# A change to a kernel

A Trainium2 kernel in raw Bass. Each change is traced through the code before it is run; then its result is given, and at the end why.

## The inputs

From the reference program:

~~~python
D_MODEL = 2048
BATCH = 1
SEQ = 256
DEPTH = 1
DEC_BATCH = 8
DEC_SEQ = 1
PAST_LEN = 1024
PAGE_SIZE = 128
N_HEADS = 8
HEAD_DIM = 64
V_DIM = 2 * HEAD_DIM
ATTN_QK = N_HEADS * 2 * HEAD_DIM
ATTN_WIDTH = N_HEADS * V_DIM
D_CONV = 1024
CONV_WIDTH = 3
D_FF = 5632
ROPE_THETA = 500000.0
ROT_DIM = HEAD_DIM // 4
Q_BLOCK = 128
LN_EPS = 1e-5
NEG_INF = -1e30
DEEPNORM_ALPHA = (2.0 * DEPTH) ** 0.25
DEEPNORM_BETA = (8.0 * DEPTH) ** -0.25
SPLIT_SIZES = (ATTN_QK, ATTN_QK, ATTN_WIDTH, D_CONV, D_CONV, D_CONV, D_MODEL, D_MODEL)
SPLIT_OFFSETS = [int(o) for o in np.cumsum(SPLIT_SIZES)[:-1]]
D_IN = int(sum(SPLIT_SIZES))
kernel_name = 'hybrid_diffattn_shortconv_macaron_deepnorm_step'
_drawn_inputs = setup_inputs
def setup_inputs(seed: int = 0) -> dict:
    key = jax.random.key(seed)
    ks = jax.random.split(key, 24)
    n_pages = PAST_LEN // PAGE_SIZE
    n_used = DEC_BATCH * n_pages
    n_pool = n_used + (n_used + 3) // 4
    def nrm(k, shape, scale):
        return jax.random.normal(k, shape, jnp.float32) * scale
    return {
        'x_prompt': nrm(ks[0], (BATCH, SEQ, D_MODEL), 1.0),
        'x_sample': nrm(ks[1], (DEC_BATCH, DEC_SEQ, D_MODEL), 1.0),
        'cache_k': nrm(ks[2], (DEPTH, n_pool, PAGE_SIZE, N_HEADS, V_DIM), 1.0),
        'cache_v': nrm(ks[3], (DEPTH, n_pool, PAGE_SIZE, N_HEADS, V_DIM), 1.0),
        'state_conv': nrm(ks[4], (DEPTH, DEC_BATCH, CONV_WIDTH - 1, D_CONV), 1.0),
        'page_table': jax.random.permutation(ks[5], n_pool)[:n_used].reshape(DEC_BATCH, n_pages).astype(jnp.int32),
        'ln_g': 1.0 + nrm(ks[6], (DEPTH, 3, D_MODEL), 0.02),
        'ln_b': nrm(ks[7], (DEPTH, 3, D_MODEL), 0.02),
        'ffn1_w_gate': nrm(ks[8], (DEPTH, D_MODEL, D_FF), D_MODEL ** -0.5),
        'ffn1_w_up': nrm(ks[9], (DEPTH, D_MODEL, D_FF), D_MODEL ** -0.5),
        'ffn1_w_down': nrm(ks[10], (DEPTH, D_FF, D_MODEL), D_FF ** -0.5 * DEEPNORM_BETA),
        'w_in': nrm(ks[11], (DEPTH, D_MODEL, D_IN), D_MODEL ** -0.5),
        'conv_w': nrm(ks[12], (DEPTH, CONV_WIDTH, D_CONV), CONV_WIDTH ** -0.5),
        'lambda_q1': nrm(ks[13], (DEPTH, HEAD_DIM), 0.1),
        'lambda_k1': nrm(ks[14], (DEPTH, HEAD_DIM), 0.1),
        'lambda_q2': nrm(ks[15], (DEPTH, HEAD_DIM), 0.1),
        'lambda_k2': nrm(ks[16], (DEPTH, HEAD_DIM), 0.1),
        'subln_g': 1.0 + nrm(ks[17], (DEPTH, V_DIM), 0.02),
        'w_attn_out': nrm(ks[18], (DEPTH, ATTN_WIDTH, D_MODEL), ATTN_WIDTH ** -0.5 * DEEPNORM_BETA),
        'w_conv_out': nrm(ks[19], (DEPTH, D_CONV, D_MODEL), D_CONV ** -0.5 * DEEPNORM_BETA),
        'w_o': nrm(ks[20], (DEPTH, D_MODEL, D_MODEL), D_MODEL ** -0.5 * DEEPNORM_BETA),
        'ffn2_w_gate': nrm(ks[21], (DEPTH, D_MODEL, D_FF), D_MODEL ** -0.5),
        'ffn2_w_up': nrm(ks[22], (DEPTH, D_MODEL, D_FF), D_MODEL ** -0.5),
        'ffn2_w_down': nrm(ks[23], (DEPTH, D_FF, D_MODEL), D_FF ** -0.5 * DEEPNORM_BETA),
    }
def setup_inputs(seed=0):
    import zlib
    import numpy as np
    out = dict(_drawn_inputs(seed))
    spreads = {}
    factors = {'lambda_q1': 7.841, 'lambda_k1': 8.0, 'lambda_q2': 7.725, 'lambda_k2': 8.0, 'subln_g': 8.0}
    for name, (base, spread) in spreads.items():
        noise = np.random.default_rng([zlib.crc32(name.encode()), seed]).standard_normal(out[name].shape)
        drawn = base * np.exp(spread * noise) if base else spread * noise
        out[name] = __import__('jax').numpy.asarray(drawn.astype(out[name].dtype))
    for name, factor in factors.items():
        out[name] = (out[name] * factor).astype(out[name].dtype)
    return out
~~~

## The kernel

This version passes the check below. Parts that the changes do not touch are left out, as marked.

~~~python
from contextlib import ExitStack, contextmanager
import numpy as np
import concourse.bass as bass
from concourse import mybir
ALU = mybir.AluOpType
ACT = mybir.ActivationFunctionType
F32 = mybir.dt.float32
F32R = mybir.dt.float32r
I32 = mybir.dt.int32
AX = mybir.AxisListType.X
P = 128
D = 2048
T = 256
B = 8
N = T + B
F = 5632
HEADS, HD, VD = 8, 64, 128
DC = 1024
PAGE, PAGES = 128, 8
DT, FT, AT = D // P, F // P, DC // P
KC, MC = 2, 4
RING = 4
LEAD = 3
WC = MC * P
ALPHA = 2.0 ** 0.25
LN_EPS = 1e-5
LAMBDA_INIT = 0.8 - 0.6
SCALE = HD ** -0.5
NEG = -1e30
ROT = 8
SLOTS = PAGES + 1
PT = 2
class Count:
    def __init__(self, n=0):
        self.n, self.term = n, 0
    def __call__(self, ahead=0):
        return self.term + (self.n + ahead)
    def add(self, by=1):
        self.n += by
        return self()
@contextmanager
def loop(eng, times, *steps):
    with eng.Fori(0, times) as i:
        starts = [c.n for c, _ in steps]
        for c, s in steps:
            c.term = i * s
        yield i
        for (c, s), n in zip(steps, starts):
            assert c.n == n + s, (c.n, n, s)
    for (c, s), n in zip(steps, starts):
        c.term, c.n = 0, n + times * s
class Progress:
    def __init__(self):
        self.split = Count()
        self.landed = [Count() for _ in range(RING)]
        self.tiles = Count()
        self.chunks = Count(RING)
        self.out = [Count(MC), Count(MC)]
    def steps(self, chunks):
        return ((self.split, 2 * chunks), *((slot, 16 * 2 * chunks // RING) for slot in self.landed),
                (self.tiles, 2 * (MC - 1)), (self.chunks, 2 * chunks), (self.out[0], MC), (self.out[1], MC))
    def skip_panel(self, banks, chunks):
        self.tiles.add(MC - 1)
        self.chunks.add(chunks)
        self.out[banks].add(MC)
def program(nc, a, out):
    with ExitStack() as ctx:
        def sem(name):
            return ctx.enter_context(nc.semaphore(name))
        top = nc.sbuf_base
        end = nc.sbuf_usable_end
        def at(name, shape, dt=F32, offset=None):
            nonlocal top
            size = int(np.prod(shape[1:])) * 4
            if offset is None:
                top = -(-top // 32) * 32
                offset, top = top, top + size
            assert offset + size <= end, (name, offset, size, end)
            return nc.alloc_sbuf_tensor_at(name, shape, dt, offset=offset)
        TILE = N * 4
# ... lines 81 to 85 left out
        w_raw = at("w_raw", [P, RING, KC, WC])
        w_hi = at("w_hi", [P, RING, KC, WC], F32R)
        w_lo = at("w_lo", [P, RING, KC, WC], F32R)
        ident = at("ident", [P, P])
        ones = at("ones", [P, P])
# ... lines 91 to 100 left out
        page_ids = at("page_ids", [1, B * PAGES], I32)
# ... lines 102 to 113 left out
        k_ring = at("k_ring", [P, 2, DC])
        qb_at = (top + 31) // 32 * 32
        q_bcast = at("q_bcast", [P, B, DC])
        v_ring = at("v_ring", [P, 8, DC], F32, qb_at)
        m_hi = at("m_hi", [P, DT, N], F32R, qb_at)
        m_lo = at("m_lo", [P, DT, N], F32R, qb_at + DT * TILE)
        v_s = at("v_s", [B, DC])
# ... lines 121 to 139 left out
        sig = at("sig", [P, 2, DT, N])
# ... lines 141 to 146 left out
        yc_hi = at("yc_hi", [P, AT, N], F32R, c_at + AT * TILE)
        yc_lo = at("yc_lo", [P, AT, N], F32R, c_at + 2 * AT * TILE)
# ... lines 149 to 151 left out
        kr_at = qb_at - 2 * DC * 4
        s_max = at("s_max", [P, P], F32, kr_at)
        s_diag = at("s_diag", [P, P], F32, kr_at + 512)
        s_rec = at("s_rec", [P, P], F32, kr_at + 1024)
        s_attn = at("s_attn", [P, B, SLOTS, HEADS], F32, kr_at + 1536)
        s_attn2 = at("s_attn2", [P, B, SLOTS, HEADS], F32, kr_at + 4096)
        s_col = at("s_col", [P, 1], F32, kr_at + 7168)
        s_weights = at("s_weights", [P, 2, PAGES * HEADS], F32, kr_at + 7200)
        s_pv = at("s_pv", [P, B, HEADS], F32, kr_at + 7200 + 512)
        ps = ctx.enter_context(nc.psum_tensor("ps", [P, 8, 512], F32))
        const_in = sem("const_in")
        page_ids_in = sem("page_ids_in")
        x_in = sem("x_in")
        made = sem("made")
        w_landed = [sem(f"w_landed{i}") for i in range(RING)]
        w_hi_ready = sem("w_hi_ready")
        w_lo_ready = sem("w_lo_ready")
        w_used = sem("w_used")
        tile_done = sem("tile_done")
        out_of = [sem("out_of_banks0"), sem("out_of_banks1")]
# ... lines 172 to 194 left out
        qb_landed = sem("qb_landed")
        k_landed = [sem("k_landed0"), sem("k_landed1")]
        k_free = sem("k_free")
        v_landed = [sem(f"v_landed{i}") for i in range(PAGES)]
        v_used = sem("v_used")
        sc_done = sem("sc_done")
        sc_masked = sem("sc_masked")
        sc_max = sem("sc_max")
# ... lines 203 to 212 left out
        ss_max1 = sem("ss_max1")
        ss_turned = sem("ss_turned")
        ss_diag = sem("ss_diag")
        ss_bcast = sem("ss_bcast")
        ss_shift = sem("ss_shift")
        ss_exp = sem("ss_exp")
        ss_sums = sem("ss_sums")
        ss_den = sem("ss_den")
        ss_attn = sem("ss_attn")
        pv_weights = sem("pv_weights")
        pv_out = sem("pv_out")
        o_s_ready = sem("o_s_ready")
        o_square = sem("o_square")
        o_sumsq = sem("o_sumsq")
# ... lines 227 to 236 left out
        q_scratch = nc.dram_tensor("q_scratch", [B, DC], F32, kind="Internal").ap()
        block = ctx.enter_context(nc.Block())
        K_CH, H_CH, A_CH = DT // KC, FT // KC, AT // KC
        FFN_PAIRS = F // WC
        OUT_PAIRS = D // WC // 2
        C_PAIRS = 3 * DC // (2 * WC)
        G_PAIRS = 2 * D // (2 * WC)
        CONSTS, MADE = 16 * 7, 8
        @block.sync
        def _(sp):
            n = Count()
            pages = Count()
            def chunk(w, k0, col):
                sp.wait_ge(w_lo_ready, n.add())
                s = (n.n - 1) % RING
                src = w[k0 * P:(k0 + KC) * P, bass.ds(col, WC)].rearrange("(k p) n -> p k n", p=P)
                sp.dma_start(w_raw[:, s], src).then_inc(w_landed[s], 16)
            def ffn(gate, up, down):
                with loop(sp, FFN_PAIRS, (n, 2 * K_CH)) as i:
                    for w in (gate, up):
                        for c in range(K_CH):
                            chunk(w, KC * c, i * WC)
                out_proj(down, H_CH)
            def out_pair(w, chunks, i, part=slice(None)):
                for p, c in [(p, c) for p in range(2) for c in range(chunks)][part]:
                    chunk(w, KC * c, i * (2 * WC) + p * WC)
            def out_proj(w, chunks):
                with loop(sp, OUT_PAIRS, (n, 2 * chunks)) as i:
                    out_pair(w, chunks, i)
            def page(cache, t, dst):
                p = sp.value_load(page_ids[0:1, bass.ds(t, 1)], min_val=0, max_val=cache.shape[1] - 1)
                return sp.dma_start(dst, cache[0, bass.ds(p, 1)].rearrange("a k h e -> (a k) (h e)"))
            def w_in_pair(i, seq=None):
                for p in range(2):
                    for c in range(K_CH):
                        chunk(a["w_in"][0], KC * c, i * (2 * WC) + p * WC)
                        if seq is not None and c % 2 == 1:
                            j = (p * K_CH + c) // 2
                            sp.wait_ge(k_free, pages.add())
                            page(a["cache_k"], seq * PAGES + j, k_ring[:, j % 2]).then_inc(k_landed[j % 2], 16)
            sp.dma_start(y_norm[:, :, 0:T], a["x_prompt_t"].rearrange("(t p) n -> p t n", p=P)).then_inc(x_in, 16)
            sp.dma_start(y_norm[:, :, T:N], a["x_sample_t"].rearrange("(t p) n -> p t n", p=P)).then_inc(x_in, 16)
            sp.dma_start(page_ids[:], a["page_table"]).then_inc(page_ids_in, 16)
            ffn(a["ffn1_w_gate"][0], a["ffn1_w_up"][0], a["ffn1_w_down"][0])
            w_in_pair(0)
            sp.wait_ge(page_ids_in, 16)
            w_in_pair(1)
            sp.wait_ge(q_kept, 1)
            sp.dma_start(q_scratch, q_s[:]).then_inc(q_stored, 16)
            sp.wait_ge(q_stored, 16)
            for b in range(B):
                sp.dma_start(q_bcast[:, b], q_scratch[b:b + 1].broadcast_to([P, DC])).then_inc(qb_landed, 16)
            with loop(sp, B, (n, 2 * K_CH), (pages, PAGES)) as i:
                w_in_pair(i + 2, i)
            def v_pages(b):
                for j in range(PAGES):
                    sp.wait_ge(v_used, b * PAGES + (j + 1))
                    page(a["cache_v"], b * PAGES + j, v_ring[:, j]).then_inc(v_landed[j], 16)
            out_pair(a["w_conv_out"][0], A_CH, 0)
            sp.wait_ge(k_free, 2 + B * PAGES)
            v_pages(0)
            out_pair(a["w_conv_out"][0], A_CH, 1)
            out_pair(a["w_attn_out"][0], A_CH, 0, slice(0, RING))
            with loop(sp, B - 1) as i:
                v_pages(i + 1)
            out_pair(a["w_attn_out"][0], A_CH, 0, slice(RING, None))
            out_pair(a["w_attn_out"][0], A_CH, 1)
            out_proj(a["w_o"][0], K_CH)
            ffn(a["ffn2_w_gate"][0], a["ffn2_w_up"][0], a["ffn2_w_down"][0])
            sp.wait_ge(ln_out, 3)
            sp.dma_start(out["y_t"].rearrange("(t p) n -> p t n", p=P), y_norm[:]).then_inc(y_stored, 16)
            sp.wait_ge(y_stored, 16)
            sp.wait_ge(kv_stored, 16 * 4)
            sp.wait_ge(conv_stored, 16 * 2)
        @block.gpsimd
        def _(pool):
            nc.gpsimd.memset(ones[:], 1.0).then_inc(made, 1)
            nc.gpsimd.memset(ident[:], 0.0).then_inc(made, 1)
            nc.gpsimd.memset(mask[:], 0.0).then_inc(made, 1)
            nc.gpsimd.memset(eps[:, 0:1], LN_EPS / ALPHA ** 2).then_inc(made, 1)
            nc.gpsimd.memset(eps[:, 1:2], LN_EPS).then_inc(made, 1)
            pool.wait_ge(made, 5)
            nc.gpsimd.affine_select(out=ident[:], in_=ident[:], compare_op=ALU.not_equal, fill=1.0, base=0,
                                    pattern=[[-1, P]], channel_multiplier=1).then_inc(made, 1)
            for j in (0, 2):
                nc.gpsimd.affine_select(out=mask[:, j], in_=mask[:, j], compare_op=ALU.is_ge, fill=NEG, base=0,
                                        pattern=[[-1, P]], channel_multiplier=1).then_inc(made, 1)
            for dst, src in ((ln_g, "ln_g"), (ln_b, "ln_b"), (conv_w, "conv_w"), (conv_state, "state_conv"),
                             (rope_cs, "rope"), (subln, "subln_g"), (lam_in, "lambdas")):
                pool.dma_start(dst[:], a[src]).then_inc(const_in, 16)
        @block.tensor
        def _(pe):
            n = Count()
            uses = [Count(), Count()]
            def panel(banks, hi, lo, chunks):
                for c in range(chunks):
                    pe.wait_ge(w_lo_ready, n.add() + RING)
                    s = (n.n - 1) % RING
                    for m in range(MC):
                        acc = ps[:, 4 * banks + m, 0:N]
                        if c == 0:
                            pe.wait_ge(out_of[banks], uses[banks].add())
                        for k in range(KC):
                            kt = c * KC + k
                            wh, wl = w_hi[:, s, k, m * P:(m + 1) * P], w_lo[:, s, k, m * P:(m + 1) * P]
                            nc.tensor.matmul(acc, wh, hi[:, kt], start=(kt == 0), stop=False)
                            nc.tensor.matmul(acc, wh, lo[:, kt], start=False, stop=False)
                            mm = nc.tensor.matmul(acc, wl, hi[:, kt], start=False, stop=(kt == chunks * KC - 1))
                        if m == MC - 1:
                            mm.then_inc(w_used, 1)
                        elif c == chunks - 1:
                            mm.then_inc(tile_done, 1)
            def pairs(times, hi, lo, chunks):
                with loop(pe, times, (n, 2 * chunks), (uses[0], MC), (uses[1], MC)):
                    for banks in range(2):
                        panel(banks, hi, lo, chunks)
            def pair(hi, lo, chunks):
                for banks in range(2):
                    panel(banks, hi, lo, chunks)
            def ffn(k):
                pairs(FFN_PAIRS, x_hi, x_lo, K_CH)
                pe.wait_ge(h_ready, 1 + FFN_PAIRS * k)
                pairs(OUT_PAIRS, h_hi, h_lo, H_CH)
            def banks_free():
                for banks in range(2):
                    pe.wait_ge(out_of[banks], uses[banks](MC))
            def layer_norm(k):
                banks_free()
                pe.wait_ge(ln_partial, k)
                nc.tensor.matmul(ps[:, 0, 0:N], ones[:], one_sum[:], start=True, stop=True).then_inc(ln_summed, 1)
                pe.wait_ge(ln_squares, k)
                nc.tensor.matmul(ps[:, 1, 0:N], ones[:], one_sum[:], start=True, stop=True).then_inc(ln_var, 1)
            def to_tokens(z):
                for j in range(3):
                    for t in range(AT):
                        w = P if j < PT else B
                        mm = nc.tensor.transpose(ps[0:w, 2 * j + t // 4, (t % 4) * P:(t % 4 + 1) * P],
                                                 z[:, t, j * P:j * P + w], ident[:])
                mm.then_inc(turned, 1)
            def from_tokens():
                for h in range(HEADS):
                    for j in range(PT):
                        mm = nc.tensor.transpose(ps[:, h // 2, (h % 2) * T + j * P:(h % 2) * T + (j + 1) * P],
                                                 qk_tok[:, j, h * VD:(h + 1) * VD], ident[:])
                mm.then_inc(back, 1)
            pe.sem_inc(w_used, RING)
            pe.sem_inc(v_used, PAGES)
            pe.sem_inc(pv_out, 2)
            for banks in range(2):
                pe.sem_inc(out_of[banks], MC)
            pe.wait_ge(made, MADE)
            pe.wait_ge(lam_prod_ready, 2)
            nc.tensor.matmul(ps[:, 7, 0:2], ones[0:HD, :], lam_prod[:], start=True, stop=True).then_inc(lam_sum, 1)
            pe.wait_ge(lam_exp, 1)
            pe.wait_ge(x_ready, 1)
# ... lines 392 to 409 left out
            def prompt_scores(h):
                if h >= 2:
                    pe.wait_ge(sc_masked, 2 * (h - 1))
                for c in range(2):
                    q, k = z_q[c * HD:(c + 1) * HD, h], z_k[c * HD:(c + 1) * HD, h]
                    bank = 2 * (h % 2) + c
                    nc.tensor.matmul(ps[:, bank, 0:P], q[:, 0:P], k[:, 0:P], start=True, stop=True)
                    mm = nc.tensor.matmul(ps[:, bank, P:3 * P], q[:, P:T], k[:, 0:T], start=True, stop=True)
                mm.then_inc(sc_done, 1)
            def prompt_values(h):
# ... lines 420 to 430 left out
                nc.tensor.matmul(ps[:, 5, P:T], v[:, 0], attn_t[:, 1], start=True, stop=False)
                nc.tensor.matmul(ps[:, 5, P:T], v[:, 1], attn_t[:, 2], start=False, stop=True).then_inc(pv_done, 1)
            prompt_scores(0)
            prompt_scores(1)
            for h in range(HEADS):
                prompt_values(h)
                if h + 2 < HEADS:
                    prompt_scores(h + 2)
            pe.wait_ge(o_ready, HEADS)
            pairs(C_PAIRS, x_hi, x_lo, K_CH)
            pairs(G_PAIRS, x_hi, x_lo, K_CH)
            pe.wait_ge(yc_ready, 1)
            pairs(OUT_PAIRS, yc_hi, yc_lo, A_CH)
            banks_free()
            pe.wait_ge(ss_max1, 1)
            nc.tensor.transpose(ps[:, 0, 0:P], s_max[:], ident[:]).then_inc(ss_turned, 1)
            pe.wait_ge(ss_diag, 1)
            nc.tensor.matmul(ps[:, 1, 0:P], ones[:], s_diag[:], start=True, stop=True).then_inc(ss_bcast, 1)
            pe.wait_ge(ss_sums, 1)
            nc.tensor.matmul(ps[:, 2, 0:P], ones[:], s_max[:], start=True, stop=True).then_inc(ss_den, 1)
            pe.wait_ge(ss_attn, 1)
            o_new = ps[:, 4, 0:B * HEADS].rearrange("p (b h) -> p b h", b=B)
            for h in range(HEADS):
                nc.tensor.matmul(o_new[:, :, h], v_s[:, h * VD:(h + 1) * VD], s_attn[0:B, :, PAGES, h],
                                 start=(h == 0), stop=True, skip_group_check=True)
            with loop(pe, B // 2) as i:
                for odd in range(2):
                    pe.wait_ge(pv_weights, i * 2 + (odd + 1))
                    pe.wait_ge(pv_out, i * 2 + (odd + 1))
                    for j in range(PAGES):
                        pe.wait_ge(v_landed[j], i * 32 + 16 * (odd + 1))
                        for h in range(HEADS):
                            mm = nc.tensor.matmul(ps[:, 3 + 4 * odd, h:h + 1], v_ring[:, j, h * VD:(h + 1) * VD],
                                                  s_weights[:, odd, j * HEADS + h:j * HEADS + h + 1],
                                                  start=(j == 0 and h == 0), stop=(j == PAGES - 1),
                                                  skip_group_check=True)
                        mm.then_inc(v_used, 1)
            pe.wait_ge(o_square, 1)
            sq = o_sq[:].rearrange("p h n -> p (h n)")
            for c in range(5):
                w = min(512, AT * N - 512 * c)
                bank = (c + 4) % 8
                mm = nc.tensor.matmul(ps[:, bank, 0:w], ones[:], sq[:, c * 512:c * 512 + w], start=True, stop=True)
            mm.then_inc(o_sumsq, 1)
            pe.wait_ge(o_split, 1)
            pairs(OUT_PAIRS, o_hi, o_lo, A_CH)
            pe.wait_ge(m_ready, OUT_PAIRS)
            pairs(OUT_PAIRS, m_hi, m_lo, K_CH)
            layer_norm(2)
# ... lines 480 to 483 left out
        def _(sc):
# ... lines 485 to 487 left out
            def split_hi(times):
                for _ in range(times):
                    s = n.n % RING
                    sc.wait_ge(w_used, n(1))
                    sc.wait_ge(w_landed[s], at_.landed[s].add(16))
                    n.add()
                    nc.scalar.activation(w_hi[:, s], w_raw[:, s], ACT.Copy).then_inc(w_hi_ready, 1)
            def take_out(banks, chunks, func, dst):
                at_.chunks.add(chunks)
                for m in range(MC):
                    if m < MC - 1:
                        sc.wait_ge(tile_done, at_.tiles.add())
                    else:
                        sc.wait_ge(w_used, at_.chunks())
                    nc.scalar.activation(dst(m), ps[:, 4 * banks + m, 0:N], func).then_inc(out_of[banks], 1)
                    out_n[banks].add()
            def ffn(last=False):
                with loop(sc, FFN_PAIRS, *at_.steps(K_CH), (panels_h, 1)) as i:
                    split_hi(K_CH - 1)
                    sc.wait_ge(h_ready, panels_h(1))
                    take_out(0, K_CH, ACT.Silu, lambda m: hid[:, m])
                    split_hi(K_CH + 1)
                    at_.skip_panel(1, K_CH)
                    sc.wait_ge(out_of[1], out_n[1]())
                    nc.scalar.activation(h_hi[:, bass.ds(i * MC, MC)], hid[:], ACT.Copy).then_inc(h_hi_ready, 1)
                    panels_h.add()
                if last:
                    split_hi(2 * H_CH * OUT_PAIRS - LEAD)
                else:
                    only_split(OUT_PAIRS, H_CH)
            def only_split(times, chunks):
                with loop(sc, times, *at_.steps(chunks)):
                    split_hi(2 * chunks)
                    at_.skip_panel(0, chunks)
                    at_.skip_panel(1, chunks)
            def layer_norm(k):
                sc.wait_ge(ln_centered, k)
                nc.scalar.activation(y_norm[:], y[:], ACT.Square).then_inc(ln_squared, 1)
                sc.wait_ge(ln_var, k)
                nc.scalar.activation(rstd[:], ps[:, 1, 0:N], ACT.Sqrt, bias=eps[:, 0:1], scale=1.0 / D).then_inc(ln_std, 1)
                if k < 3:
                    sc.wait_ge(ln_out, k)
                    nc.scalar.activation(x_hi[:], y_norm[:], ACT.Copy).then_inc(x_hi_ready, 1)
            def z_pair(tile, func=ACT.Copy):
                for banks in range(2):
                    split_hi(K_CH - 1)
                    take_out(banks, K_CH, func, lambda m: tile(MC * banks + m))
                    split_hi(1)
            def tokens(*dst):
                k = tokens.n = tokens.n + 1
                sc.wait_ge(turned, k)
                for j, d in enumerate(dst):
                    w = P if j < PT else B
                    src = ps[0:w, 2 * j:2 * j + 2].rearrange("p b n -> p (b n)")
                    nc.scalar.activation(d, src, ACT.Copy).then_inc(tok_ready, 1)
            tokens.n = 0
            def turned_back(k, z):
                sc.wait_ge(back, k)
                nc.scalar.activation(z[:, :, 0:T], ps[:, 0:4].rearrange("p b (h t) -> p (b h) t", h=2),
                                     ACT.Copy).then_inc(back_ready, 1)
# ... lines 548 to 568 left out
            def prompt_exp(h):
                sc.wait_ge(sc_max, h + 1)
                s = h % 2
                for c in range(2):
                    for j in range(2):
                        blocks = prob[:, s, c, 0:1] if j == 0 else prob[:, s, c, 1:3]
                        i = 2 * c + j
                        nc.scalar.activation(blocks, blocks, ACT.Exp, bias=stats[:, s, 4 + i:5 + i],
                                             accum_out=stats[:, s, 8 + i:9 + i]).then_inc(sc_exp, 1)
            def prompt_out(h):
                sc.wait_ge(at_turned, h + 1)
                if h >= 1:
                    sc.wait_ge(pv_done, h)
                nc.scalar.activation(attn_t[:], ps[:, 4, 0:3 * P].rearrange("p (b q) -> p b q", b=3),
                                     ACT.Copy).then_inc(att_ready, 1)
                sc.wait_ge(pv_done, h + 1)
                nc.scalar.activation(o_all[:, h, 0:T], ps[:, 5, 0:T], ACT.Copy).then_inc(o_ready, 1)
# ... lines 586 to 592 left out
            sc.wait_ge(kv_stored, 16 * 4)
            sc.wait_ge(sc_masked, 2 * HEADS)
            with loop(sc, C_PAIRS, *at_.steps(K_CH)) as i:
                z_pair(lambda m: z_all[:, bass.ds(i * 8 + m, 1)])
# ... lines 597 to 599 left out
            sc.wait_ge(conv_done, 1)
            nc.scalar.activation(yc_hi[:], conv_o[:], ACT.Copy).then_inc(conv_hi, 1)
            sc.wait_ge(yc_ready, 1)
            sc.wait_ge(conv_stored, 16 * 2)
            with loop(sc, G_PAIRS, *at_.steps(K_CH)) as i:
                z_pair(lambda m: sig_all[:, bass.ds(i * 8 + m, 1)], ACT.Sigmoid)
            only_split(OUT_PAIRS, A_CH)
            sc.wait_ge(ss_shift, 1)
            nc.scalar.activation(scores[:], scores[:], ACT.Exp, scale=SCALE).then_inc(ss_exp, 1)
            sc.wait_ge(ss_attn, 1)
            def pv_result(b):
                sc.wait_ge(v_used, PAGES * (b + 2))
                nc.scalar.activation(s_pv[:, b], ps[:, 3 + 4 * (b % 2), 0:HEADS], ACT.Copy).then_inc(pv_out, 1)
            for b in range(B):
                if b >= 2:
                    pv_result(b - 2)
                nc.scalar.activation(s_weights[:, b % 2], s_attn[:, b, 0:PAGES].rearrange("p s h -> p (s h)"),
                                     ACT.Copy).then_inc(pv_weights, 1)
            pv_result(B - 2)
            pv_result(B - 1)
            sc.wait_ge(o_s_ready, 1)
            nc.scalar.activation(o_sq[:], o_all[:], ACT.Square).then_inc(o_square, 1)
            sc.wait_ge(o_sumsq, 1)
            sq = o_sq[:].rearrange("p h n -> p (h n)")
            nc.scalar.activation(sq[:, 0:2048], ps[:, 4:8].rearrange("p b n -> p (b n)"), ACT.Sqrt,
                                 bias=eps[:, 1:2], scale=1.0 / VD).then_inc(o_std, 1)
            nc.scalar.activation(sq[:, 2048:], ps[:, 0, 0:AT * N - 2048], ACT.Sqrt,
                                 bias=eps[:, 1:2], scale=1.0 / VD).then_inc(o_std, 1)
            sc.wait_ge(o_scaled, 1)
            nc.scalar.activation(o_hi[:], o_all[:], ACT.Copy).then_inc(o_hi_ready, 1)
            panels_m = Count()
            with loop(sc, OUT_PAIRS, *at_.steps(A_CH), (panels_m, 2)) as i:
# ... lines 632 to 641 left out
        def _(v):
# ... lines 643 to 646 left out
            V = nc.vector
            def then(ins):
                ins.then_inc(dve_step, 1)
                v.wait_ge(dve_step, own.add())
            def split_lo(times, page=None):
                for _ in range(times):
                    s = n.n % RING
                    v.wait_ge(w_hi_ready, n.add())
                    at_.landed[s].add(16)
                    V.tensor_tensor(w_lo[:, s], w_raw[:, s], w_hi[:, s].bitcast(F32), ALU.subtract).then_inc(w_lo_ready, 1)
                    if page is not None and n.n % 2 == 0:
                        page()
            def wait_tile(m, chunks):
                if m == 0:
                    at_.chunks.add(chunks)
                if m < MC - 1:
                    v.wait_ge(tile_done, at_.tiles.add())
                else:
                    v.wait_ge(w_used, at_.chunks())
# ... lines 666 to 675 left out
            def out_proj(chunks, factor):
                with loop(v, OUT_PAIRS, *at_.steps(chunks), (own, 2)) as i:
                    for banks in range(2):
                        split_lo(chunks - 1)
                        residual_panel(banks, chunks, i * 8 + MC * banks, factor)
                        split_lo(1)
            def ffn(last=False):
                with loop(v, FFN_PAIRS, *at_.steps(K_CH), (panels_h, 1)) as i:
                    split_lo(2 * K_CH - 1)
                    at_.skip_panel(0, K_CH)
                    for m in range(MC):
                        v.wait_ge(out_of[0], out_n[0](m + 1 - MC))
                        wait_tile(m, K_CH)
                        V.tensor_tensor(hid[:, m], hid[:, m], ps[:, MC + m, 0:N], ALU.mult).then_inc(out_of[1], 1)
                    out_n[1].add(MC)
                    split_lo(1)
                    v.wait_ge(h_hi_ready, panels_h.add())
                    V.tensor_tensor(h_lo[:, bass.ds(i * MC, MC)], hid[:],
                                    h_hi[:, bass.ds(i * MC, MC)].bitcast(F32), ALU.subtract).then_inc(h_ready, 1)
                if not last:
                    out_proj(H_CH, 0.5 / ALPHA)
                    return
                for i in range(2 * OUT_PAIRS):
                    more = i < 2 * OUT_PAIRS - 1
                    split_lo(H_CH - (1 if more else LEAD))
                    residual_panel(i % 2, H_CH, MC * i, 0.5 / ALPHA)
                    split_lo(1 if more else 0)
            def over_tiles(x):
                return x.rearrange("p (a n) -> p a n", a=1).broadcast_to([P, DT, N])
# ... lines 705 to 723 left out
            def z_pair(page=None):
                split_lo(2 * K_CH, page)
                at_.skip_panel(0, K_CH)
                at_.skip_panel(1, K_CH)
            k_in = [Count(), Count()]
            k_turn = Count()
            def page_scores(seq):
                def one():
                    j = k_turn.n % PAGES
                    k_turn.add()
                    keys = k_ring[:, j % 2]
                    v.wait_ge(k_landed[j % 2], k_in[j % 2].add(16))
                    q = q_bcast[:, bass.ds(seq, 1)].rearrange("p a e -> p (a e)")
                    then(V.tensor_tensor(keys, keys, q, ALU.mult))
                    dst = scores_flat[:, bass.ds(seq * (SLOTS * 16) + j * 16, 16)]
                    V.tensor_reduce(dst, keys.rearrange("p (g d) -> p g d", d=HD), AX, ALU.add).then_inc(k_free, 1)
                return one
# ... lines 741 to 855 left out
            v.wait_ge(conv_hi, 1)
            V.tensor_tensor(yc_lo[:], conv_o[:], yc_hi[:].bitcast(F32), ALU.subtract).then_inc(yc_ready, 1)
            with loop(v, G_PAIRS, *at_.steps(K_CH), (k_in[0], 64), (k_in[1], 64), (k_turn, PAGES), (own, PAGES)) as i:
                z_pair(page_scores(i + (1 + C_PAIRS)))
            def gate_tile(c, t):
                return sig[:, c, bass.ds(t, 1)].rearrange("p a n -> p (a n)")
            for banks in range(2):
                v.wait_ge(out_of[banks], out_n[banks]())
            with loop(v, OUT_PAIRS, *at_.steps(A_CH)) as i:
                for banks in range(2):
                    split_lo(A_CH - 1)
                    for m in range(MC):
                        wait_tile(m, A_CH)
                        g = gate_tile(1, i * 8 + (MC * banks + m))
                        V.tensor_tensor(g, g, ps[:, 4 * banks + m, 0:N], ALU.mult).then_inc(out_of[banks], 1)
                        out_n[banks].add()
                    split_lo(1)
            V.tensor_reduce(s_max[:].rearrange("p (b c) -> p b c", b=B), scores[:].rearrange("p b s c -> p b c s"),
                            AX, ALU.max).then_inc(ss_max1, 1)
            v.wait_ge(ss_turned, 1)
            then(V.tensor_reduce(s_col[:], ps[:, 0, 0:P], AX, ALU.max))
            V.tensor_scalar(s_diag[:], ident[:], s_col[:], None, ALU.mult).then_inc(ss_diag, 1)
            v.wait_ge(ss_bcast, 1)
            top_score = ps[:, 1, 0:P].rearrange("p (b a c) -> p b a c", b=B, a=1).broadcast_to([P, B, SLOTS, 16])
            V.tensor_tensor(scores[:], scores[:], top_score, ALU.subtract).then_inc(ss_shift, 1)
            v.wait_ge(ss_exp, 1)
            V.tensor_reduce(s_max[:].rearrange("p (b c) -> p b c", b=B), scores[:].rearrange("p b s c -> p b c s"),
                            AX, ALU.add).then_inc(ss_sums, 1)
            v.wait_ge(ss_den, 1)
            then(V.reciprocal(s_rec[:], ps[:, 2, 0:P]))
            rec = s_rec[:].rearrange("p (b a h c) -> p b a h c", b=B, a=1, c=2)
            then(V.tensor_scalar(rec[:, :, 0, :, 1], rec[:, :, 0, :, 1], lam[:, 2:3], None, ALU.mult))
            e = scores[:].rearrange("p b s (h c) -> p b s h c", c=2)
            V.tensor_tensor(s_attn[:], e[:, :, :, :, 0], rec[:, :, :, :, 0].broadcast_to([P, B, SLOTS, HEADS]), ALU.mult)
            then(V.tensor_tensor(s_attn2[:], e[:, :, :, :, 1], rec[:, :, :, :, 1].broadcast_to([P, B, SLOTS, HEADS]), ALU.mult))
            V.tensor_tensor(s_attn[:], s_attn[:], s_attn2[:], ALU.add).then_inc(ss_attn, 1)
            v.wait_ge(pv_out, 2 + B)
            V.tensor_tensor(o_all[:, :, T:N].rearrange("p h b -> p b h"), s_pv[:],
                            ps[:, 4, 0:B * HEADS].rearrange("p (b h) -> p b h", b=B), ALU.add).then_inc(o_s_ready, 1)
            v.wait_ge(o_std, 2)
            then(V.reciprocal(o_sq[:], o_sq[:]))
            V.scalar_tensor_tensor(o_all[:].rearrange("p h n -> p (h n)"), o_all[:].rearrange("p h n -> p (h n)"),
                                   subln[:], o_sq[:].rearrange("p h n -> p (h n)"), ALU.mult, ALU.mult).then_inc(o_scaled, 1)
            v.wait_ge(o_hi_ready, 1)
            V.tensor_tensor(o_lo[:], o_all[:], o_hi[:].bitcast(F32), ALU.subtract).then_inc(o_split, 1)
            panels_m = Count()
            with loop(v, OUT_PAIRS, *at_.steps(A_CH), (panels_m, 1)) as i:
                for banks in range(2):
                    split_lo(A_CH - 1)
                    for m in range(MC):
                        wait_tile(m, A_CH)
                        g = gate_tile(0, i * 8 + (MC * banks + m))
                        V.tensor_tensor(g, g, ps[:, 4 * banks + m, 0:N], ALU.mult).then_inc(out_of[banks], 1)
# ... lines 909 to 920 left out
def rope_tables():
    inv = np.power(np.float32(500000.0), -np.arange(0, 2 * ROT, 2, dtype=np.float32) / np.float32(2 * ROT))
    pos = np.full((P, 3), PAGE * PAGES, np.float32)
    for j in range(PT):
        pos[:, j] = np.arange(j * P, (j + 1) * P)
    ang = (pos[:, :, None] * inv.astype(np.float32)).astype(np.float32)
    return np.stack([np.cos(ang), np.sin(ang)], axis=1).astype(np.float32)
_PLAIN = ["cache_k", "cache_v", "ffn1_w_gate", "ffn1_w_up", "ffn1_w_down", "w_in", "w_attn_out", "w_conv_out",
          "w_o", "ffn2_w_gate", "ffn2_w_up", "ffn2_w_down"]
_OUTS = {"y_t": (D, N), "k_prompt": (T, DC), "v_prompt": (T, DC), "k_sample": (B, DC), "v_sample": (B, DC),
         "conv_prompt_t": (DC, 2), "conv_sample_t": (DC, B, 2)}
def kernel(**inputs):
# ... lines 933 to 949 left out
    for name, v in arrays.items():
        v = np.ascontiguousarray(v)
        feed["in_" + name] = v
        args[name] = nc.dram_tensor("in_" + name, v.shape, mybir.dt.from_np(v.dtype), kind="ExternalInput").ap()
    for name, shape in _OUTS.items():
        outs[name] = nc.dram_tensor("out_" + name, shape, F32, kind="ExternalOutput").ap()
# ... lines 956 to 966 left out
~~~

## The check

Each version is built for the chip and then run in the instruction-level simulator with its race detector on. The run must end, and the outputs must be finite and agree with the reference within bounds. A version can fail by a data race, a semaphore race, a deadlock, NaN or inf, wrong values, a read of memory that it has not written, or a refusal by the build. The simulator fills memory that was never written with NaN and refuses most reads of bytes that still belong to an earlier tile. The race detector takes semaphore waits and drains, with what follows from them, as order. Queue order serves between TensorE's matmuls and transposes, except in the row-tile case below; on another engine it does not order a compute instruction's write after an earlier compute instruction's read, whatever the distance. It also counts as data races, when nothing orders them, two engines on one PSUM bank and 32-partition quadrant, reads included; two matmuls from different row tiles of one tiling mode into one bank and quadrant; and two Pool instructions in which different Q7 cores both read or both write the same 16 partitions, the cores being counted from each operand's start partition. A wait on an engine's compute instruction covers its earlier compute instructions. Most reads of SBUF or PSUM bytes last written under another tensor's name are refused, padding included.

## Change 1, to the kernel above

~~~diff
--- before.py
+++ after.py
@@ -114,7 +114,6 @@
         k_ring = at("k_ring", [P, 2, DC])
         qb_at = (top + 31) // 32 * 32
         q_bcast = at("q_bcast", [P, B, DC])
-        v_ring = at("v_ring", [P, 8, DC], F32, qb_at)
         m_hi = at("m_hi", [P, DT, N], F32R, qb_at)
         m_lo = at("m_lo", [P, DT, N], F32R, qb_at + DT * TILE)
         v_s = at("v_s", [B, DC])
@@ -156,8 +155,8 @@
         s_attn = at("s_attn", [P, B, SLOTS, HEADS], F32, kr_at + 1536)
         s_attn2 = at("s_attn2", [P, B, SLOTS, HEADS], F32, kr_at + 4096)
         s_col = at("s_col", [P, 1], F32, kr_at + 7168)
-        s_weights = at("s_weights", [P, 2, PAGES * HEADS], F32, kr_at + 7200)
-        s_pv = at("s_pv", [P, B, HEADS], F32, kr_at + 7200 + 512)
+        s_weights = at("s_weights", [P, B, PAGES, HEADS, 2], F32R, qb_at)
+        s_pv = at("s_pv", [P, B, HEADS], F32, qb_at + 4096)
         ps = ctx.enter_context(nc.psum_tensor("ps", [P, 8, 512], F32))
         const_in = sem("const_in")
         page_ids_in = sem("page_ids_in")
@@ -195,8 +194,6 @@
         qb_landed = sem("qb_landed")
         k_landed = [sem("k_landed0"), sem("k_landed1")]
         k_free = sem("k_free")
-        v_landed = [sem(f"v_landed{i}") for i in range(PAGES)]
-        v_used = sem("v_used")
         sc_done = sem("sc_done")
         sc_masked = sem("sc_masked")
         sc_max = sem("sc_max")
@@ -219,8 +216,9 @@
         ss_sums = sem("ss_sums")
         ss_den = sem("ss_den")
         ss_attn = sem("ss_attn")
+        pv_weights_hi = sem("pv_weights_hi")
         pv_weights = sem("pv_weights")
-        pv_out = sem("pv_out")
+        new_done = sem("new_done")
         o_s_ready = sem("o_s_ready")
         o_square = sem("o_square")
         o_sumsq = sem("o_sumsq")
@@ -242,6 +240,8 @@
         C_PAIRS = 3 * DC // (2 * WC)
         G_PAIRS = 2 * D // (2 * WC)
         CONSTS, MADE = 16 * 7, 8
+        SIDE = N
+        NEW = SIDE + 128
         @block.sync
         def _(sp):
             n = Count()
@@ -263,17 +263,21 @@
             def out_proj(w, chunks):
                 with loop(sp, OUT_PAIRS, (n, 2 * chunks)) as i:
                     out_pair(w, chunks, i)
-            def page(cache, t, dst):
-                p = sp.value_load(page_ids[0:1, bass.ds(t, 1)], min_val=0, max_val=cache.shape[1] - 1)
+            def page_numbers(seq):
+                return nc.values_load_multi_w_load_instructions(
+                    page_ids[0:1, bass.ds(seq * PAGES, PAGES)], engines=[mybir.EngineType.SP],
+                    min_val=0, max_val=a["cache_k"].shape[1] - 1)[1]
+            def page(cache, p, dst):
                 return sp.dma_start(dst, cache[0, bass.ds(p, 1)].rearrange("a k h e -> (a k) (h e)"))
             def w_in_pair(i, seq=None):
+                ids = None if seq is None else page_numbers(seq)
                 for p in range(2):
                     for c in range(K_CH):
                         chunk(a["w_in"][0], KC * c, i * (2 * WC) + p * WC)
                         if seq is not None and c % 2 == 1:
                             j = (p * K_CH + c) // 2
                             sp.wait_ge(k_free, pages.add())
-                            page(a["cache_k"], seq * PAGES + j, k_ring[:, j % 2]).then_inc(k_landed[j % 2], 16)
+                            page(a["cache_k"], ids[j], k_ring[:, j % 2]).then_inc(k_landed[j % 2], 16)
             sp.dma_start(y_norm[:, :, 0:T], a["x_prompt_t"].rearrange("(t p) n -> p t n", p=P)).then_inc(x_in, 16)
             sp.dma_start(y_norm[:, :, T:N], a["x_sample_t"].rearrange("(t p) n -> p t n", p=P)).then_inc(x_in, 16)
             sp.dma_start(page_ids[:], a["page_table"]).then_inc(page_ids_in, 16)
@@ -289,18 +293,16 @@
             with loop(sp, B, (n, 2 * K_CH), (pages, PAGES)) as i:
                 w_in_pair(i + 2, i)
             def v_pages(b):
+                ids = page_numbers(b)
                 for j in range(PAGES):
-                    sp.wait_ge(v_used, b * PAGES + (j + 1))
-                    page(a["cache_v"], b * PAGES + j, v_ring[:, j]).then_inc(v_landed[j], 16)
+                    sp.wait_ge(w_lo_ready, n.add())
+                    s = (n.n - 1) % RING
+                    page(a["cache_v"], ids[j], w_raw[:, s].rearrange("p k n -> p (k n)")).then_inc(w_landed[s], 16)
             out_pair(a["w_conv_out"][0], A_CH, 0)
-            sp.wait_ge(k_free, 2 + B * PAGES)
-            v_pages(0)
-            out_pair(a["w_conv_out"][0], A_CH, 1)
-            out_pair(a["w_attn_out"][0], A_CH, 0, slice(0, RING))
-            with loop(sp, B - 1) as i:
-                v_pages(i + 1)
-            out_pair(a["w_attn_out"][0], A_CH, 0, slice(RING, None))
-            out_pair(a["w_attn_out"][0], A_CH, 1)
+            for b in range(B):
+                out_pair(a["w_conv_out"][0], A_CH, 1, slice(b, b + 1))
+                v_pages(b)
+            out_proj(a["w_attn_out"][0], A_CH)
             out_proj(a["w_o"][0], K_CH)
             ffn(a["ffn2_w_gate"][0], a["ffn2_w_up"][0], a["ffn2_w_down"][0])
             sp.wait_ge(ln_out, 3)
@@ -328,8 +330,10 @@
         def _(pe):
             n = Count()
             uses = [Count(), Count()]
-            def panel(banks, hi, lo, chunks):
+            def panel(banks, hi, lo, chunks, after=None):
                 for c in range(chunks):
+                    if after is not None and c > 0:
+                        after(c - 1)
                     pe.wait_ge(w_lo_ready, n.add() + RING)
                     s = (n.n - 1) % RING
                     for m in range(MC):
@@ -346,6 +350,8 @@
                             mm.then_inc(w_used, 1)
                         elif c == chunks - 1:
                             mm.then_inc(tile_done, 1)
+                if after is not None:
+                    after(chunks - 1)
             def pairs(times, hi, lo, chunks):
                 with loop(pe, times, (n, 2 * chunks), (uses[0], MC), (uses[1], MC)):
                     for banks in range(2):
@@ -380,8 +386,6 @@
                                                  qk_tok[:, j, h * VD:(h + 1) * VD], ident[:])
                 mm.then_inc(back, 1)
             pe.sem_inc(w_used, RING)
-            pe.sem_inc(v_used, PAGES)
-            pe.sem_inc(pv_out, 2)
             for banks in range(2):
                 pe.sem_inc(out_of[banks], MC)
             pe.wait_ge(made, MADE)
@@ -440,31 +444,37 @@
             pairs(C_PAIRS, x_hi, x_lo, K_CH)
             pairs(G_PAIRS, x_hi, x_lo, K_CH)
             pe.wait_ge(yc_ready, 1)
-            pairs(OUT_PAIRS, yc_hi, yc_lo, A_CH)
+            panel(0, yc_hi, yc_lo, A_CH)
+            pe.wait_ge(ss_max1, 1)
+            nc.tensor.transpose(ps[:, 0, SIDE:SIDE + P], s_max[:], ident[:]).then_inc(ss_turned, 1)
+            pe.wait_ge(ss_diag, 1)
+            nc.tensor.matmul(ps[:, 1, SIDE:SIDE + P], ones[:], s_diag[:], start=True, stop=True).then_inc(ss_bcast, 1)
+            panel(1, yc_hi, yc_lo, A_CH)
+            pe.wait_ge(ss_sums, 1)
+            nc.tensor.matmul(ps[:, 2, SIDE:SIDE + P], ones[:], s_max[:], start=True, stop=True).then_inc(ss_den, 1)
+            pe.wait_ge(ss_attn, 1)
+            o_new = ps[:, 7, NEW:NEW + B * HEADS].rearrange("p (b h) -> p b h", b=B)
+            for h in range(HEADS):
+                mm = nc.tensor.matmul(o_new[:, :, h], v_s[:, h * VD:(h + 1) * VD], s_attn[0:B, :, PAGES, h],
+                                      start=(h == 0), stop=True, skip_group_check=True)
+            mm.then_inc(new_done, 1)
+            pe.wait_ge(pv_weights, 1)
+            def page_values(b):
+                bank = 7 if b < B // 2 else 3
+                for j in range(PAGES):
+                    pe.wait_ge(w_lo_ready, n.add() + RING)
+                    s = (n.n - 1) % RING
+                    hi, lo = (w[:, s].rearrange("p k n -> p (k n)") for w in (w_hi, w_lo))
+                    for h in range(HEADS):
+                        acc = ps[:, bank, SIDE + 16 * (b % 4) + 2 * h:SIDE + 16 * (b % 4) + 2 * h + 2]
+                        nc.tensor.matmul(acc, hi[:, h * VD:(h + 1) * VD], s_weights[:, b, j, h],
+                                         start=(b == B // 2 and j == 0 and h == 0), stop=False, skip_group_check=True)
+                        mm = nc.tensor.matmul(acc, lo[:, h * VD:(h + 1) * VD], s_weights[:, b, j, h],
+                                              start=False, stop=(j == PAGES - 1), skip_group_check=True)
+                    mm.then_inc(w_used, 1)
+            for banks in range(2):
+                panel(banks, yc_hi, yc_lo, A_CH, after=lambda c: page_values(A_CH * banks + c))
             banks_free()
-            pe.wait_ge(ss_max1, 1)
-            nc.tensor.transpose(ps[:, 0, 0:P], s_max[:], ident[:]).then_inc(ss_turned, 1)
-            pe.wait_ge(ss_diag, 1)
-            nc.tensor.matmul(ps[:, 1, 0:P], ones[:], s_diag[:], start=True, stop=True).then_inc(ss_bcast, 1)
-            pe.wait_ge(ss_sums, 1)
-            nc.tensor.matmul(ps[:, 2, 0:P], ones[:], s_max[:], start=True, stop=True).then_inc(ss_den, 1)
-            pe.wait_ge(ss_attn, 1)
-            o_new = ps[:, 4, 0:B * HEADS].rearrange("p (b h) -> p b h", b=B)
-            for h in range(HEADS):
-                nc.tensor.matmul(o_new[:, :, h], v_s[:, h * VD:(h + 1) * VD], s_attn[0:B, :, PAGES, h],
-                                 start=(h == 0), stop=True, skip_group_check=True)
-            with loop(pe, B // 2) as i:
-                for odd in range(2):
-                    pe.wait_ge(pv_weights, i * 2 + (odd + 1))
-                    pe.wait_ge(pv_out, i * 2 + (odd + 1))
-                    for j in range(PAGES):
-                        pe.wait_ge(v_landed[j], i * 32 + 16 * (odd + 1))
-                        for h in range(HEADS):
-                            mm = nc.tensor.matmul(ps[:, 3 + 4 * odd, h:h + 1], v_ring[:, j, h * VD:(h + 1) * VD],
-                                                  s_weights[:, odd, j * HEADS + h:j * HEADS + h + 1],
-                                                  start=(j == 0 and h == 0), stop=(j == PAGES - 1),
-                                                  skip_group_check=True)
-                        mm.then_inc(v_used, 1)
             pe.wait_ge(o_square, 1)
             sq = o_sq[:].rearrange("p h n -> p (h n)")
             for c in range(5):
@@ -603,20 +613,16 @@
             sc.wait_ge(conv_stored, 16 * 2)
             with loop(sc, G_PAIRS, *at_.steps(K_CH)) as i:
                 z_pair(lambda m: sig_all[:, bass.ds(i * 8 + m, 1)], ACT.Sigmoid)
-            only_split(OUT_PAIRS, A_CH)
+            split_hi(A_CH)
             sc.wait_ge(ss_shift, 1)
             nc.scalar.activation(scores[:], scores[:], ACT.Exp, scale=SCALE).then_inc(ss_exp, 1)
+            split_hi(A_CH)
             sc.wait_ge(ss_attn, 1)
-            def pv_result(b):
-                sc.wait_ge(v_used, PAGES * (b + 2))
-                nc.scalar.activation(s_pv[:, b], ps[:, 3 + 4 * (b % 2), 0:HEADS], ACT.Copy).then_inc(pv_out, 1)
-            for b in range(B):
-                if b >= 2:
-                    pv_result(b - 2)
-                nc.scalar.activation(s_weights[:, b % 2], s_attn[:, b, 0:PAGES].rearrange("p s h -> p (s h)"),
-                                     ACT.Copy).then_inc(pv_weights, 1)
-            pv_result(B - 2)
-            pv_result(B - 1)
+            nc.scalar.activation(s_weights[:, :, :, :, 0], s_attn[:, :, 0:PAGES], ACT.Copy).then_inc(pv_weights_hi, 1)
+            split_hi(2 * A_CH + B * PAGES)
+            for k in range(2 * 2):
+                at_.skip_panel(k % 2, A_CH)
+            at_.chunks.add(B * PAGES)
             sc.wait_ge(o_s_ready, 1)
             nc.scalar.activation(o_sq[:], o_all[:], ACT.Square).then_inc(o_square, 1)
             sc.wait_ge(o_sumsq, 1)
@@ -861,37 +867,57 @@
                 return sig[:, c, bass.ds(t, 1)].rearrange("p a n -> p (a n)")
             for banks in range(2):
                 v.wait_ge(out_of[banks], out_n[banks]())
-            with loop(v, OUT_PAIRS, *at_.steps(A_CH)) as i:
-                for banks in range(2):
-                    split_lo(A_CH - 1)
-                    for m in range(MC):
-                        wait_tile(m, A_CH)
-                        g = gate_tile(1, i * 8 + (MC * banks + m))
-                        V.tensor_tensor(g, g, ps[:, 4 * banks + m, 0:N], ALU.mult).then_inc(out_of[banks], 1)
-                        out_n[banks].add()
-                    split_lo(1)
+            def conv_gated(banks, t0, chunks):
+                for m in range(MC):
+                    wait_tile(m, chunks)
+                    g = sig[:, 1, t0 + m]
+                    V.tensor_tensor(g, g, ps[:, 4 * banks + m, 0:N], ALU.mult).then_inc(out_of[banks], 1)
+                    out_n[banks].add()
+            v.wait_ge(k_free, 2 + B * PAGES)
             V.tensor_reduce(s_max[:].rearrange("p (b c) -> p b c", b=B), scores[:].rearrange("p b s c -> p b c s"),
                             AX, ALU.max).then_inc(ss_max1, 1)
+            split_lo(A_CH)
             v.wait_ge(ss_turned, 1)
-            then(V.tensor_reduce(s_col[:], ps[:, 0, 0:P], AX, ALU.max))
+            then(V.tensor_reduce(s_col[:], ps[:, 0, SIDE:SIDE + P], AX, ALU.max))
             V.tensor_scalar(s_diag[:], ident[:], s_col[:], None, ALU.mult).then_inc(ss_diag, 1)
+            conv_gated(0, 0, A_CH)
             v.wait_ge(ss_bcast, 1)
-            top_score = ps[:, 1, 0:P].rearrange("p (b a c) -> p b a c", b=B, a=1).broadcast_to([P, B, SLOTS, 16])
+            top_score = ps[:, 1, SIDE:SIDE + P].rearrange("p (b a c) -> p b a c", b=B, a=1).broadcast_to([P, B, SLOTS, 16])
             V.tensor_tensor(scores[:], scores[:], top_score, ALU.subtract).then_inc(ss_shift, 1)
+            split_lo(1)
             v.wait_ge(ss_exp, 1)
             V.tensor_reduce(s_max[:].rearrange("p (b c) -> p b c", b=B), scores[:].rearrange("p b s c -> p b c s"),
                             AX, ALU.add).then_inc(ss_sums, 1)
+            split_lo(1)
             v.wait_ge(ss_den, 1)
-            then(V.reciprocal(s_rec[:], ps[:, 2, 0:P]))
+            then(V.reciprocal(s_rec[:], ps[:, 2, SIDE:SIDE + P]))
             rec = s_rec[:].rearrange("p (b a h c) -> p b a h c", b=B, a=1, c=2)
             then(V.tensor_scalar(rec[:, :, 0, :, 1], rec[:, :, 0, :, 1], lam[:, 2:3], None, ALU.mult))
             e = scores[:].rearrange("p b s (h c) -> p b s h c", c=2)
             V.tensor_tensor(s_attn[:], e[:, :, :, :, 0], rec[:, :, :, :, 0].broadcast_to([P, B, SLOTS, HEADS]), ALU.mult)
             then(V.tensor_tensor(s_attn2[:], e[:, :, :, :, 1], rec[:, :, :, :, 1].broadcast_to([P, B, SLOTS, HEADS]), ALU.mult))
             V.tensor_tensor(s_attn[:], s_attn[:], s_attn2[:], ALU.add).then_inc(ss_attn, 1)
-            v.wait_ge(pv_out, 2 + B)
+            split_lo(2)
+            v.wait_ge(pv_weights_hi, 1)
+            V.tensor_tensor(s_weights[:, :, :, :, 1], s_attn[:, :, 0:PAGES], s_weights[:, :, :, :, 0].bitcast(F32),
+                            ALU.subtract).then_inc(pv_weights, 1)
+            conv_gated(1, MC, A_CH)
+            before = A_CH + (A_CH - 1) * PAGES
+            split_lo(before - 1)
+            conv_gated(0, 2 * MC, before)
+            split_lo(before + PAGES)
+            conv_gated(1, 3 * MC, PAGES + before)
+            split_lo(PAGES + 1)
+            at_.chunks.add(PAGES)
+            v.wait_ge(new_done, 1)
+            v.wait_ge(w_used, at_.chunks())
+            for half, bank in enumerate((7, 3)):
+                ins = V.tensor_reduce(s_pv[:, half * B // 2:(half + 1) * B // 2],
+                                      ps[:, bank, SIDE:SIDE + 64].rearrange("p (b h c) -> p b h c", b=B // 2, c=2),
+                                      AX, ALU.add)
+            then(ins)
             V.tensor_tensor(o_all[:, :, T:N].rearrange("p h b -> p b h"), s_pv[:],
-                            ps[:, 4, 0:B * HEADS].rearrange("p (b h) -> p b h", b=B), ALU.add).then_inc(o_s_ready, 1)
+                            ps[:, 7, NEW:NEW + B * HEADS].rearrange("p (b h) -> p b h", b=B), ALU.add).then_inc(o_s_ready, 1)
             v.wait_ge(o_std, 2)
             then(V.reciprocal(o_sq[:], o_sq[:]))
             V.scalar_tensor_tensor(o_all[:].rearrange("p h n -> p (h n)"), o_all[:].rearrange("p h n -> p (h n)"),
~~~

### Trace

1. Hunks, in order.
- `v_ring`, `v_landed`, `v_used` and `pv_out` go; `pv_weights_hi` and `new_done` come.
- `s_weights` becomes `[P,8,8,8,2]` F32R at `qb_at` (4096 bytes); `s_pv` sits at `qb_at + 4096`.
- `SIDE` = 264, `NEW` = 392.
- SP: page ids load eight at a time; V pages enter `w_raw` slots on `w_lo_ready`/`w_landed`, eight after each chunk of conv pair 1.
- PE: `panel` gains `after`; the presets of the removed semaphores go.
- PE: the softmax transpose and matmuls go to banks 0, 1, 2 at column 264, between conv panels; `o_new` goes to bank 7 at 392; `page_values` to banks 7 and 3.
- ScalarE: splits of 4, 4 and 72 around the exp and the hi copy of `s_weights`.
- VectorE: `conv_gated` is interleaved with the softmax; a lo half of `s_weights`; two reduces into `s_pv`.

2. How far ahead do the splitters run? The last `ffn` has `split_hi(2 * H_CH * OUT_PAIRS - LEAD)`, and VectorE ends on `H_CH - LEAD`, so both stand 3 chunks ahead. Numbering from the first conv chunk, with `A_CH` = 4: panel A is 1–4, panel B 5–8, panel C 9, 18, 27, 36, panel D 45, 54, 63, 72. Pages are b0 10–17, b1 19–26, b2 28–35, b3 37–44, b4 46–53, b7 73–80. SP's `slice(b, b + 1)` followed by `v_pages(b)` gives this order.

3. Do the totals agree? ScalarE splits 4+4+72 = 80. VectorE splits 4+1+1+2+27+36+9 = 80. VectorE's `w_used` targets are 4, 8, 8+28 = 36, 36+36 = 72, then 80; these are the last chunks of panels A to D and the last page. ScalarE's bookkeeping adds 16+64 = 80. The counts match.

4. Deadlock? `ss_den` follows panel B, which needs chunk 8. VectorE splits 4–7, then 8 after `ss_shift`, then 9 after `ss_sums`, all before `v.wait_ge(ss_den, 1)`. ScalarE's second `split_hi(A_CH)` covers 8–11; chunk 11 needs chunk 7 used, which panel B supplies. `split_lo(2)` takes 10 and 11, and `pv_weights` follows. `split_lo(27)` reaches 38, which needs chunk 34 used. `split_lo(36)` reaches 74, which needs chunk 70 used, and panel D's `out_of[1]` was given by `conv_gated(1, MC, A_CH)`. Every wait can be met.

5. `s_max` aliases `k_ring`. The new `v.wait_ge(k_free, 2 + B * PAGES)` waits for the last reduce that reads `keys`, the constant SP used before, so the write is ordered.

6. Bank 0. The transpose writes columns 264:392, inside 512, behind panel A on TensorE's own queue, which the check accepts. Earlier readers are covered by panel A's `out_of[0]` wait. VectorE reads bank 0 only after `v.wait_ge(ss_turned, 1)`, both the reduce and `conv_gated` m=0. This bank is ordered.

7. Bank 1. PE runs `pe.wait_ge(ss_diag, 1)` and then `matmul(ps[:, 1, SIDE:SIDE + P], ones[:], s_diag[:], ...)`, incrementing `ss_bcast`. VectorE increments `ss_diag`, then runs `conv_gated(0, 0, A_CH)`, and only afterwards `v.wait_ge(ss_bcast, 1)`. At m=1 it reads `ps[:, 1, 0:N]` on all 128 partitions. Is that read ordered with the matmul?
- Read after write: `wait_tile(1, ...)` waits on `tile_done` from panel A's last chunk, which precedes the matmul. The m=0 wait is earlier still. No `split_lo` lies between `ss_diag` and this read.
- Write after read: PE's only wait before the matmul is `ss_diag`, raised by an instruction issued before `conv_gated`. `out_of[0]` is next awaited by panel C.

The columns are disjoint (0:264 against 264:392). The Trainium skill, page "PSUM — Partial Sum Buffer", states that two engines on one bank and quadrant collide even at different addresses, and the check counts this as a data race. Both accesses are released by the same `ss_diag` increment and nothing orders them.

8. Bank 2. The `ss_den` matmul waits for `ss_sums`, raised after `conv_gated(0, 0, ...)`, which covers the m=2 read. The reciprocal waits for `ss_den`. Panel C comes after `pe.wait_ge(pv_weights, 1)`, later on VectorE than the reciprocal and than the `top_score` read of bank 1. Those three are closed.

9. Bank 7, first use. `o_new` is written after `ss_attn`. `conv_gated(1, MC, A_CH)` reads `ps[:, 7, 0:N]` at m=3, waiting for `w_used` at 8, which is panel B's last matmul and precedes `o_new`. `split_lo(2)` reaches back only to chunk 7 used. `new_done` is awaited much later. This is a second unordered pair. Further, pages 10 and 11 are split before that `conv_gated`, and PE needs only `pv_weights`, chunk 9 and `out_of[0]` to reach `page_values(0)`. Its bank 7 writes for pages 10 and 11 are unordered with the same read.

10. Bank 3. `page_values(4)` needs chunk 46, split after `conv_gated(0, 2 * MC, before)`, so the `w_lo_ready` wait covers the read. During `conv_gated(1, 3 * MC, ...)` PE writes only bank 3 while banks 4–7 are read. The final reduces wait for `w_used` at 80 and for `new_done`, and `then(ins)` orders `s_pv`. The later `o_sumsq` matmuls follow `o_square`, hence `o_s_ready`.

11. Accumulation bits. `o_new` with `start=(h == 0)` clears bank 7's bits. The b0–b3 groups use columns 264–327, so their first matmuls overwrite, as the same page of the Trainium skill describes for disjoint columns. Panel D's start clears bits, not data, after b3 ends. Bank 3 is cleared at b=4. Summing the two columns gives (hi+lo)·(w0+w1), which is the intended product.

12. Operands. `s_weights` lies over `q_bcast`, whose last read precedes `ss_attn`. Both halves are written under the new name before `pv_weights`. The operands are 4-byte types, the moving operand is `[128, 2]` F32R, and each VectorE instruction has one PSUM input at most. Space does not grow, since `v_ring` was an alias. On `values_load_multi_w_load_instructions`, eight unrolled calls of eight values, and on a two-column F32R matmul, the Trainium skill does not say; these remain a possible refusal. The lines that write `m_hi` over `s_pv` are left out.

13. Weighing. The ring counts hold and no cycle appears. The bank 1 pair of step 7 lacks an ordering on every schedule and is met first. The bank 7 pairs of step 9 come later. A build refusal over registers is possible but not shown by the printed lines. The forecast is a PSUM bank conflict reported as a data race, between the `ss_bcast` matmul and the m=1 read in `conv_gated(0, 0, A_CH)`.

Verdict before the run: it fails with a data race (chance of passing: 4 in 100).

### Result

The version failed with a data race.

~~~text
PsumBankConflict: PSUM bank conflict (core 0): PE WRITE(ps) and the earlier DVE READ(ps) both use PSUM bank 1, partitions 0-31, and nothing orders them: the earlier instruction is DVE instruction #839 and engine PE is only synchronized with DVE instructions through #837.
Prior Instruction I-13460 : DVE TensorTensor wait:S[tile_done]>=140 out=[dt.float32@sig_97_set+4488:[[8448, 128], [1, 264]]] in=[dt.float32@sig_97_set+4488:[[8448, 128], [1, 264]], dt.float32@ps_set+512:[[4096, 128], [1, 264]]] op=AluOpType.mult  update:S[out_of_banks0]++1
Current Instruction I-6467 :  PE Matmult wait:S[ss_diag]>=1 out=[dt.float32@ps_set+776:[[4096, 128], [1, 128]]] in=[dt.float32@s_diag_109_set:[[128, 128], [1, 128]], dt.float32@ones_57_set:[[128, 128], [1, 128]]] start_tensor_calc=True stop_tensor_calc=True tile_size=(128, 128) tile_position=(0, 0)  update:S[ss_bcast]++1
~~~

## Trying a fix

Step 7 found this pair: PE's write of bank 1 is the matmul waiting on ss_diag, and DVE #839 is the m=1 product, two past #837, the ss_diag instruction. Step 9's bank 7 pairs are the same slip around ss_attn and are mended too.

~~~diff
--- before.py
+++ after.py
@@ -880,6 +880,6 @@
             v.wait_ge(ss_turned, 1)
             then(V.tensor_reduce(s_col[:], ps[:, 0, SIDE:SIDE + P], AX, ALU.max))
+            conv_gated(0, 0, A_CH)
             V.tensor_scalar(s_diag[:], ident[:], s_col[:], None, ALU.mult).then_inc(ss_diag, 1)
-            conv_gated(0, 0, A_CH)
             v.wait_ge(ss_bcast, 1)
             top_score = ps[:, 1, SIDE:SIDE + P].rearrange("p (b a c) -> p b a c", b=B, a=1).broadcast_to([P, B, SLOTS, 16])
@@ -897,4 +897,5 @@
             V.tensor_tensor(s_attn[:], e[:, :, :, :, 0], rec[:, :, :, :, 0].broadcast_to([P, B, SLOTS, HEADS]), ALU.mult)
             then(V.tensor_tensor(s_attn2[:], e[:, :, :, :, 1], rec[:, :, :, :, 1].broadcast_to([P, B, SLOTS, HEADS]), ALU.mult))
+            conv_gated(1, MC, A_CH)
             V.tensor_tensor(s_attn[:], s_attn[:], s_attn2[:], ALU.add).then_inc(ss_attn, 1)
             split_lo(2)
@@ -902,5 +903,4 @@
             V.tensor_tensor(s_weights[:, :, :, :, 1], s_attn[:, :, 0:PAGES], s_weights[:, :, :, :, 0].bitcast(F32),
                             ALU.subtract).then_inc(pv_weights, 1)
-            conv_gated(1, MC, A_CH)
             before = A_CH + (A_CH - 1) * PAGES
             split_lo(before - 1)
~~~

Each gating now precedes the increment that releases the PE write, so ss_diag covers the bank 1 read and ss_attn the bank 7 read, also for page_values. Panel A is finished before ss_turned and panel B before ss_den, so no wait becomes circular. The semaphore totals and PSUM columns stay as they were. The remaining risk is a fault in the later page accumulation or in left-out lines that the first stop hid; it looks modest. Chance of passing: 83 in 100.

The patched version passed the check.

The run confirms that the patched version keeps every order the check asks for; it was not run on a chip. The patch cures the bank 1 fault. No run tested the bank 7 hunks alone. It gives up the overlap of the `ss_bcast` and `o_new` matmuls with the gate products. A PE wait `pe.wait_ge(out_of[0], uses[0](MC))` before the `ss_bcast` matmul would order the bank 1 pair as well; it was not run, and it leaves the bank 7 pairs of step 9 as they were.

## Why change 1 failed

The rule is in the check and in the Trainium skill, page "PSUM — Partial Sum Buffer": two engines on one bank and quadrant collide even at disjoint columns.

In the kernel before the change the same gate multiply read bank 1, but `banks_free()` stood before the softmax matmuls.

A chip would be harmed whenever the two overlap: that page gives `PSUM_COLLISION`, status 1004 and mostly wrong reads (not run on a chip).

The trace in hindsight. Step 7 decided it and named the reported pair. Its sentence "Both accesses are released by the same `ss_diag` increment" is false: the read waits on `tile_done` and merely follows `ss_diag` in VectorE's program. Step 10's "PE writes only bank 3" is false: while m=0 reads bank 4, PE may still write banks 5–7 of chunk 72; each read waits for its own bank, so no fault follows. Step 2's lead of 3 chunks was inferred from `LEAD`; the opening splits are left out. The build accepted `values_load_multi_w_load_instructions` and the two-column F32R matmul, settling step 12's doubt. Step 9's bank 7 race was not run separately; in the patched version that gate read comes before the `ss_attn` increment.

To carry over. When a change adds or moves an access to a PSUM bank, list every other engine's accesses to the same 32-partition quadrants of that bank, and find for each pair an order that follows from semaphore waits or drains. Disjoint columns in one bank and quadrant give no protection.
